# A change to a kernel

A Trainium2 kernel in Tile. Each change is traced through the code before it is run; then its result is given, and at the end why.

## The inputs

From the reference program:

~~~python
D_MODEL = 1024
BATCH = 1
SEQ = 1024
DEPTH = 1
D_MIX = D_MODEL
D_SSM = D_MIX // 2
D_ATTN = D_MIX // 2
SSM_GROUP_CH = 16
SSM_GROUPS = D_SSM // SSM_GROUP_CH
SSM_STATE = 64
HEAD_DIM = 64
N_HEADS = D_ATTN // HEAD_DIM
KV_HEADS = 2
Q_PER_KV = N_HEADS // KV_HEADS
WINDOW = 128
BLOCK = 128
D_PLE = 256
EPS = 1e-6
SPLIT_SIZES = (D_SSM, D_SSM, N_HEADS * HEAD_DIM, KV_HEADS * HEAD_DIM, KV_HEADS * HEAD_DIM, D_ATTN)
SPLIT_IDX = tuple(int(s) for s in np.cumsum(SPLIT_SIZES)[:-1])
D_IN = sum(SPLIT_SIZES)
kernel_name = "hymba_s5_swa_sink_alibi_layer"
_first_inputs = setup_inputs
_narrow_inputs = setup_inputs
~~~

The reference program's inputs, by name, type and shape:

~~~text
x: float32 [1, 1024, 1024]
p: float32 [1, 1, 1024, 256]
pre_norm_g: float32 [1, 1024]
w_in: float32 [1, 1024, 2304]
ssm_lam_re: float32 [1, 32, 64]
ssm_lam_im: float32 [1, 32, 64]
ssm_log_step: float32 [1, 32]
ssm_b_re: float32 [1, 32, 64, 16]
ssm_b_im: float32 [1, 32, 64, 16]
ssm_c_re: float32 [1, 32, 16, 64]
ssm_c_im: float32 [1, 32, 16, 64]
ssm_d: float32 [1, 512]
ssm_w_glu: float32 [1, 512, 512]
ssm_b_glu: float32 [1, 512]
attn_sinks: float32 [1, 8]
w_out: float32 [1, 1024, 1024]
post_norm_g: float32 [1, 1024]
pl_w_proj: float32 [1, 256, 1024]
pl_w_gate: float32 [1, 1024, 1024]
pl_b_gate: float32 [1, 1024]
~~~

## The kernel

This version passes the check below. Parts that the changes do not touch are left out, as marked.

~~~python
import math
from contextlib import ExitStack
from functools import partial
import numpy as np
import concourse.bass as bass
import concourse.tile as tile
from concourse import mybir
from concourse.masks import make_identity
F32 = mybir.dt.float32
F32R = mybir.dt.float32r
I32 = mybir.dt.int32
AF = mybir.ActivationFunctionType
ALU = mybir.AluOpType
AX = mybir.AxisListType
PSUM = bass.MemoryType.PSUM
DRAM = bass.MemoryType.DRAM
P = 128
D = 1024
T = 1024
KT = D // P
HALF = 512
G = 32
N = 64
PC = 16
CH = 8
NC = T // CH
EPS = 1e-6
HEADS = 8
NB = T // P
AHEAD = 20
BUFS = dict(t4=4, w_st=2, w_hi=4, w_lo=4, ta=2, mt=1, m=1, w=2, sw=2, qt=2, tz=2, co=2, si=2, u=2, e0=2, e1=1,
            coef=2, t7=2, stat=12, ps_mm=4, ps_tab=2, ps_w=1, ps_y=1)
MAGIC = 1.5 * 2.0**23
TWO_PI = 2.0 * math.pi
def _split_const(value, bits):
    m, e = math.frexp(value)
    return math.ldexp(math.floor(math.ldexp(m, bits)), e - bits)
PI_1 = _split_const(TWO_PI, 9)
PI_2 = _split_const(TWO_PI - PI_1, 11)
PI_3 = TWO_PI - PI_1 - PI_2
LN2_1 = _split_const(math.log(2.0), 11)
LN2_2 = math.log(2.0) - LN2_1
def layer_kernel(
    tc, x_in, xT, xS, pT, w_in, w_glu, w_out, w_gate, w_proj, vecs, sinks,
    lam_re, lam_im, log_step, bc, ssm_d, out,
):
    nc = tc.nc
    V, S, Q, PE = nc.vector, nc.scalar, nc.gpsimd, nc.tensor
    with ExitStack() as top:
        cp = top.enter_context(tc.tile_pool(name="const", bufs=1))
        mp = top.enter_context(tc.tile_pool(name="main", bufs=1))
        pp = top.enter_context(tc.tile_pool(name="psum", bufs=4, space=PSUM))
        dp = top.enter_context(tc.tile_pool(name="scratch", bufs=1, space=DRAM))
        w_in012 = [mp.tile([P, KT, P], F32, name="w_in012", tag="t4", bufs=BUFS["t4"]) for _ in range(3)]
        vec = cp.tile([P, 28], F32, name="vec")
        nc.scalar.dma_start(out=vec, in_=vecs)
        for i in range(3):
            nc.scalar.dma_start(out=w_in012[i][:, 0], in_=w_in[i][:, 0])
        ident = cp.tile([P, P], F32, name="ident")
        make_identity(nc, ident)
        g_pre, g_post = vec[:, 0:8], vec[:, 8:16]
        hb_gate = cp.tile([P, 8], F32, name="hb_gate")
        hb_glu = cp.tile([P, 4], F32, name="hb_glu")
        def t16(shape, dt, name):
            return mp.tile(shape, dt, name=name, tag="t16", bufs=7)
        def t4(shape, dt, name):
            return mp.tile(shape, dt, name=name, tag="t4", bufs=BUFS["t4"])
        def t2(shape, dt, name, tag):
            return mp.tile(shape, dt, name=name, tag=tag, bufs=BUFS[tag])
        def bank(tag, shape=(P, 512)):
            return pp.tile(list(shape), F32, name="ps_" + tag, tag=tag, bufs=BUFS["ps_" + tag])
        def split_to(hi, lo, t):
            S.activation(hi, t, AF.Copy)
            V.tensor_tensor(out=lo, in0=t, in1=hi.bitcast(F32), op=ALU.subtract)
        def load_part(hi, lo, src, ks, st=None):
            if st is None:
                st = t2([P, ks.stop - ks.start, P], F32, "w_st", "w_st")
            i = nc.sync.dma_start(out=st, in_=src[:, ks])
            split_to(hi, lo, st)
            return i
        w_last = []
        def load_split(src, kt):
            w = []
            for k in range(0, kt, 4):
                n = min(4, kt - k)
                hi = t2([P, n, P], F32R, "w_hi", "w_hi")
                lo = t2([P, n, P], F32R, "w_lo", "w_lo")
                w_last[:] = [load_part(hi, lo, src, slice(k, k + n))]
                w.append((hi, lo))
            return w
        def products(ps, w, act, ks, first=True, last=True):
            ah, al = act
            for n, (kw, ka) in enumerate(ks):
                wh, wl = (t[:, kw % 4, :] for t in w[kw // 4])
                f, l = first and n == 0, last and n == len(ks) - 1
                for h, o in enumerate(ps):
                    yield PE.matmul(o, lhsT=wh, rhs=ah(ka, h), start=f, stop=False)
                for h, o in enumerate(ps):
                    yield PE.matmul(o, lhsT=wh, rhs=al(ka, h), start=False, stop=False)
                for h, o in enumerate(ps):
                    yield PE.matmul(o, lhsT=wl, rhs=ah(ka, h), start=False, stop=l)
        def product(*args, **kw):
            for _ in products(*args, **kw):
                pass
        def by_half(tiles, n=4):
            return lambda k, h: tiles[k // n][:, k % n, h * HALF : (h + 1) * HALF]
        def over_partitions(sumsq, others):
            ps = bank("w")
            for t in range(8):
                PE.matmul(ps[:, t : t + 1], lhsT=sumsq[:, t * P : (t + 1) * P],
                          rhs=ones_col, start=True, stop=True)
                next(others, None)
            return ps[:, 0:8]
        def row_rstd(sums, name, between):
            v = cp.tile([P, 8], F32, name=name + "v")
            V.tensor_scalar(out=v, in0=sums, scalar1=1.0 / D, scalar2=EPS, op0=ALU.mult, op1=ALU.add)
            r = cp.tile([P, 8], F32, name=name + "r")
            V.tensor_scalar(out=r.bitcast(I32), in0=v.bitcast(I32), scalar1=-0.5, scalar2=float(0x5F3759DF), op0=ALU.mult, op1=ALU.add)
            V.tensor_scalar(out=v, in0=v, scalar1=-0.5, scalar2=None, op0=ALU.mult)
            e = cp.tile([P, 8], F32, name=name + "e")
            for _ in range(3):
                V.tensor_tensor(out=e, in0=r, in1=r, op=ALU.mult)
                V.tensor_tensor(out=e, in0=e, in1=v, op=ALU.mult)
                last = V.scalar_tensor_tensor(out=r, in0=e, scalar=1.5, in1=r, op0=ALU.add, op1=ALU.mult)
            if between:
                between(last)
            rb = t4([P, T], F32, name + "b")
            for h in range(2):
                pb = bank("yw"[h])
                for t in range(4):
                    PE.transpose(pb[:, t * P : (t + 1) * P],
                                 r[:, 4 * h + t : 4 * h + t + 1].broadcast_to([P, P]), ident)
                S.copy(out=rb[:, h * HALF : (h + 1) * HALF], in_=pb)
            return rb
        ones_col = cp.tile([P, 1], F32, name="ones_col")
        V.memset(ones_col, 1.0)
        S.activation(cp.tile([P, 1], F32, name="first"), ones_col, AF.Copy)
        V.tensor_scalar(out=hb_gate, in0=vec[:, 16:24], scalar1=0.5, scalar2=None, op0=ALU.mult)
        V.tensor_scalar(out=hb_glu, in0=vec[:, 24:28], scalar1=0.5, scalar2=None, op0=ALU.mult)
        x_hi = [t16([P, 4, T], F32R, f"x_hi{i}") for i in range(2)]
        x_lo = [t16([P, 4, T], F32R, f"x_lo{i}") for i in range(2)]
        xact = (by_half(x_hi), by_half(x_lo))
        x_st = t16([P, 4, T], F32, "x_st")
        x_sq = t16([P, 4, D], F32, "x_sq")
        sums = cp.tile([P, 8], F32, name="sums")
        def place(k):
            return (x_st if k < 4 else x_sq)[:, k % 4, :]
        def load_x(k, t=slice(0, T)):
            st, hi, lo = place(k)[:, t], x_hi[k // 4][:, k % 4, t], x_lo[k // 4][:, k % 4, t]
            i = nc.sync.dma_start(out=st, in_=xT[k * P : (k + 1) * P, t])
            S.activation(hi, st, AF.Copy, scale=g_pre[:, k : k + 1])
            V.scalar_tensor_tensor(out=lo, in0=st, scalar=g_pre[:, k : k + 1],
                                   in1=hi.bitcast(F32), op0=ALU.mult, op1=ALU.subtract)
            return i
        def square_x(t):
            sq = place(t)
            i = nc.sync.dma_start(out=sq, in_=x_in[t * P : (t + 1) * P, :])
            S.activation(sq, sq, AF.Square, accum_out=sums[:, t : t + 1])
            return i
        u_dr = [dp.tile([P, CH, NC], F32, name=f"u_dr{c}") for c in range(4)]
        y_dr = [dp.tile([P, CH, NC], F32, name=f"y_dr{c}") for c in range(4)]
        z_dr = [dp.tile([P, CH, NC], F32, name=f"z_dr{c}") for c in range(4)]
        def by_step(t):
            return t.rearrange("p (c j) -> p c j", j=CH)
        def evac_u(c, ps):
            u_sb = t4([P, CH, NC], F32, "u_sb")
            for h, o in enumerate(ps):
                V.tensor_tensor(
                    out=u_sb[:, :, h * 64 : (h + 1) * 64].rearrange("p j c -> p c j"),
                    in0=by_step(o), in1=by_step(rstd[:, h * HALF : (h + 1) * HALF]), op=ALU.mult)
            nc.sync.dma_start(out=u_dr[c], in_=u_sb)
        def psum_pair(tag="mm"):
            return [bank(tag) for _ in range(2)]
        warm = bank("y")
        for _ in range(21):
            PE.transpose(warm[:, 0:P], ident, ident)
        w012 = []
        for i in range(2):
            w012.append([(t2([P, 4, P], F32R, "w_hi", "w_hi"), t2([P, 4, P], F32R, "w_lo", "w_lo")) for _ in range(2)])
        w2 = t16([P, 2, KT, P], F32R, "w_2")
        w012.append([(w2[:, 0, 4 * i : 4 * i + 4], w2[:, 1, 4 * i : 4 * i + 4]) for i in range(2)])
        ps012 = [psum_pair(), psum_pair(), psum_pair("tab")]
        def load_w(i, a, b):
            hi, lo = (t[:, a % 4 : a % 4 + b - a] for t in w012[i][a // 4])
            st = w_in012[i][:, a:b]
            if a:
                nc.sync.dma_start(out=st, in_=w_in[i][:, a:b])
            split_to(hi, lo, st)
        with tc.manual_schedule(engines={mybir.EngineType.Activation, mybir.EngineType.DVE}):
            load_x(0, slice(0, HALF))
            load_w(0, 0, 1)
            load_w(1, 0, 1)
            load_w(2, 0, 1)
            load_x(0, slice(HALF, T))
            for i in range(3):
                load_w(i, 1, 4)
        for k in (1, 2, 3):
            early = load_x(k)
        for i in range(3):
            load_w(i, 4, KT)
        for k in range(4, KT):
            load_x(k)
        for t in range(8):
            loaded = square_x(t)
        def first_tiles(lo, hi):
            for h in range(2 if lo == 0 else 0):
                for i in range(3):
                    product([ps012[i][h]], w012[i], tuple(lambda k, _, f=f: f(k, h) for f in xact), [(0, 0)], last=False)
            for k in range(max(lo, 1), hi):
                for i in range(3):
                    product(ps012[i], w012[i], xact, [(k, k)], first=k == 0, last=k == KT - 1)
        chain, u_first = [], []
        with tc.manual_schedule(engines={mybir.EngineType.PE}):
            first_tiles(0, 4)
        def fourth_tile(ins):
            chain.append(ins)
            first_tiles(4, KT)
            with tc.high_priority():
                for ps in ps012:
                    u_sb = t4([P, CH, NC], F32, "u_sb")
                    for h, o in enumerate(ps):
                        S.copy(out=u_sb[:, :, h * 64 : (h + 1) * 64].rearrange("p j c -> p c j"), in_=by_step(o))
                    u_first.append(u_sb)
            w3.extend(load_split(w_in[3], KT))
            ps3.extend(psum_pair())
            product(ps3, w3, xact, [(k, k) for k in range(5)], last=False)
        w3, ps3 = [], []
        with tc.manual_schedule(engines={mybir.EngineType.PE}):
            with tc.high_priority():
                rstd = row_rstd(sums, "pre", fourth_tile)
            product(ps3, w3, xact, [(k, k) for k in range(5, KT)], first=False)
        with tc.high_priority():
            for c, u_sb in enumerate(u_first):
                V.tensor_tensor(out=u_sb, in0=u_sb, in1=rstd.rearrange("p (c j) -> p j c", j=CH), op=ALU.mult)
                nc.sync.dma_start(out=u_dr[c], in_=u_sb)
        def project(m):
            w = load_split(w_in[m], KT)
            ps = psum_pair()
            product(ps, w, xact, [(k, k) for k in range(KT)])
            return ps
        carved, carved_n = [], list(range(4))
        def small(shape, name):
            n = math.prod(shape[1:])
            if not carved or carved[1] + n > 512:
                carved[:] = [t2([P, 512], F32, "setup", ("co", "co", "si", "si")[carved_n.pop(0)]), 0]
            t = carved[0][:, carved[1] : carved[1] + n]
            carved[1] += n
            return t if len(shape) == 2 else t.rearrange("p (a b) -> p a b", b=shape[2])
        def kept(shape, name):
            return cp.tile(shape, F32, name=name)
        sgn = cp.tile([P, 1], F32, name="sgn")
        V.memset(sgn[0:64], -1.0)
        V.memset(sgn[64:128], 1.0)
        setup_loads = ExitStack()
        setup_loads.enter_context(tc.issue_after(early.ins))
        lam = small([P, 2, G], "lam")
        lst = small([P, G], "lst")
        for h in range(2):
            r = slice(64 * h, 64 * h + 64)
            nc.sync.dma_start(out=lam[r, 0, :], in_=lam_re)
            nc.sync.dma_start(out=lam[r, 1, :], in_=lam_im)
        nc.sync.dma_start(out=lst, in_=log_step.broadcast_to([P, G]))
        ddt = cp.tile([P, G], F32, name="ddt")
        nc.sync.dma_start(out=ddt, in_=ssm_d)
        setup_loads.close()
        def ts(o, i, s1, s2=None, op0=ALU.mult, op1=ALU.add):
            if s2 is None:
                V.tensor_scalar(out=o, in0=i, scalar1=s1, scalar2=None, op0=op0)
            else:
                V.tensor_scalar(out=o, in0=i, scalar1=s1, scalar2=s2, op0=op0, op1=op1)
        def tt(o, a, b, op):
            V.tensor_tensor(out=o, in0=a, in1=b, op=op)
        def stt(o, a, s, b, op0, op1):
            V.scalar_tensor_tensor(out=o, in0=a, scalar=s, in1=b, op0=op0, op1=op1)
        def exp_exact(x, n, name, minus_one=None):
            ts(x, x, -87.0, 88.0, ALU.max, ALU.min)
            t = small([P, n], name + "t")
            kf = small([P, n], name + "k")
            ts(t, x, 1.0 / math.log(2.0), MAGIC + 127.0)
            ts(kf, t, -(MAGIC + 127.0), None, ALU.add)
            V.tensor_scalar(out=t.bitcast(I32), in0=t.bitcast(I32), scalar1=23, scalar2=None,
                            op0=ALU.logical_shift_left)
            stt(x, kf, -LN2_1, x, ALU.mult, ALU.add)
            stt(x, kf, -LN2_2, x, ALU.mult, ALU.add)
            p = kf
            ts(p, x, 1.0 / 5040.0)
            for d in (720.0, 120.0, 24.0, 6.0, 2.0, 1.0):
                stt(p, p, 1.0 / d, x, ALU.add, ALU.mult)
            e = small([P, n], name + "e")
            stt(e, p, 1.0, t, ALU.add, ALU.mult)
            if minus_one is not None:
                tt(p, p, t, ALU.mult)
                stt(minus_one, t, -1.0, p, ALU.add, ALU.add)
            return e
        step = exp_exact(lst, G, "st")
        ab = small([P, 2, G], "ab")
        tt(ab, lam, step.unsqueeze(1).broadcast_to([P, 2, G]), ALU.mult)
        ea = small([P, 2, G], "ea")
        ts(ea[:, 0, :], ab[:, 0, :], 1.0)
        ts(ea[:, 1, :], ab[:, 0, :], float(CH))
        em1 = small([P, 2 * G], "em1")
        ee = exp_exact(ea.rearrange("p a g -> p (a g)"), 2 * G, "ex", em1)
        r8 = kept([P, G], "r8")
        V.tensor_copy(out=r8, in_=ee[:, G : 2 * G])
        NA = 8
        ang = small([P, NA, G], "ang")
        ts(ang[:, 0, :], ab[:, 1, :], 1.0)
        for j in range(NA - 1):
            ts(ang[:, 1 + j, :], ab[:, 1, :], float(CH * 2**j))
        rot = small([P, NA, G], "rot")
        ts(rot, ang, 1.0 / TWO_PI, MAGIC)
        ts(rot, rot, -MAGIC, None, ALU.add)
        for c in (PI_1, PI_2, PI_3):
            stt(ang, rot, -c, ang, ALU.mult, ALU.add)
        ts(ang, ang, -3.1415925, 3.1415925, ALU.max, ALU.min)
        sn = small([P, NA, G], "sn")
        S.activation(sn, ang, AF.Sin)
        cm = rot
        S.activation(cm, ang, AF.Sin, scale=0.5)
        tt(cm, cm, cm, ALU.mult)
        ts(cm, cm, -2.0)
        cs = small([P, NA, G], "cs")
        ts(cs, cm, 1.0, None, ALU.add)
        setup_rest = ExitStack()
        setup_rest.enter_context(tc.issue_after(chain[0].ins))
        L_re = kept([P, 9, G], "L_re")
        L_im = kept([P, 9, G], "L_im")
        V.memset(L_re[:, 0, :], 1.0)
        V.memset(L_im[:, 0, :], 0.0)
        tt(L_re[:, 1, :], ee[:, 0:G], cs[:, 0, :], ALU.mult)
        tt(L_im[:, 1, :], ee[:, 0:G], sn[:, 0, :], ALU.mult)
        f1 = small([P, G], "f1")
        f2 = small([P, G], "f2")
        co_re = small([P, G], "co_re")
        co_im = small([P, G], "co_im")
        num = small([P, G], "num")
        den = small([P, G], "den")
        tt(num, em1[:, 0:G], cs[:, 0, :], ALU.mult)
        tt(num, num, cm[:, 0, :], ALU.add)
        tt(den, lam[:, 0, :], lam[:, 0, :], ALU.mult)
        tt(f1, lam[:, 1, :], lam[:, 1, :], ALU.mult)
        tt(den, den, f1, ALU.add)
        V.reciprocal(out=den, in_=den)
        tt(f1, num, lam[:, 0, :], ALU.mult)
        tt(f2, L_im[:, 1, :], lam[:, 1, :], ALU.mult)
        tt(co_re, f1, f2, ALU.add)
        tt(co_re, co_re, den, ALU.mult)
        tt(f1, L_im[:, 1, :], lam[:, 0, :], ALU.mult)
        tt(f2, num, lam[:, 1, :], ALU.mult)
        tt(co_im, f1, f2, ALU.subtract)
        tt(co_im, co_im, den, ALU.mult)
        def cmul(o_re, o_im, a_re, a_im, b_re_, b_im_, shape, name):
            n = math.prod(shape[1:])
            def temp(tag):
                return t2([P, n], F32, name, tag).rearrange("p (a b) -> p a b", b=shape[2])
            t1, t2_, t3, t4_ = (temp(t) for t in ("qt", "qt", "w", "w"))
            tt(t1, a_re, b_re_, ALU.mult)
            tt(t2_, a_im, b_im_, ALU.mult)
            tt(t3, a_re, b_im_, ALU.mult)
            tt(t4_, a_im, b_re_, ALU.mult)
            tt(o_re, t1, t2_, ALU.subtract)
            tt(o_im, t3, t4_, ALU.add)
        def powers(lo, n, by):
            def b(t):
                return t[:, by : by + 1, :].broadcast_to([P, n, G])
            cmul(L_re[:, by + lo : by + lo + n, :], L_im[:, by + lo : by + lo + n, :],
                 L_re[:, lo : lo + n, :], L_im[:, lo : lo + n, :], b(L_re), b(L_im), [P, n, G], f"L{by}")
        powers(1, 1, 1)
        powers(1, 2, 2)
        powers(1, 4, 4)
        LB_re_, LB_im_ = (kept([P, G, CH], n) for n in ("LB_re", "LB_im"))
        LB_re, LB_im = (t.rearrange("p g k -> p k g") for t in (LB_re_, LB_im_))
        ts(LB_re[:, CH - 1, :], co_re, 1.0)
        ts(LB_im[:, CH - 1, :], co_im, 1.0)
        for n in (1, 2, 4):
            a, b = slice(CH - n, CH), slice(CH - 2 * n, CH - n)
            cmul(LB_re[:, b, :], LB_im[:, b, :], LB_re[:, a, :], LB_im[:, a, :],
                 L_re[:, n : n + 1, :].broadcast_to([P, n, G]), L_im[:, n : n + 1, :].broadcast_to([P, n, G]), [P, n, G], f"LB{n}")
        V.tensor_scalar(out=LB_re_, in0=LB_re_, scalar1=sgn[:, 0:1], scalar2=-1.0, op0=ALU.mult, op1=ALU.mult)
        ts(L_im, L_im, sgn[:, 0:1])
        setup_rest.close()
        nsn = sn
        ts(nsn, sn, sgn[:, 0:1])
        e0 = [t2([P, G, 16], F32, "e0", "e0") for _ in range(2)]
        e1 = t2([P, 2, G, 8], F32, "e1", "e1")
        e1 = [e1[:, 0], e1[:, 1]]
        for e, base, levels in ((e0, 1, 4), (e1, 5, 3)):
            Q.memset(e[0][:, :, 0:1], 1.0)
            Q.memset(e[1][:, :, 0:1], 0.0)
            V.tensor_copy(out=e[0][:, :, 1], in_=cs[:, base, :])
            V.tensor_copy(out=e[1][:, :, 1], in_=nsn[:, base, :])
            for l in range(1, levels):
                n = 2**l
                w_re = cs[:, base + l, :].unsqueeze(2).broadcast_to([P, G, n])
                w_im = nsn[:, base + l, :].unsqueeze(2).broadcast_to([P, G, n])
                cmul(e[0][:, :, n : 2 * n], e[1][:, :, n : 2 * n], e[0][:, :, 0:n], e[1][:, :, 0:n],
                     w_re, w_im, [P, G, n], f"e{base}_{l}")
        GB = 4
        WID = GB * NC
        def big(name, tag):
            return t2([P, WID], F32, name, tag)
        t7_dr = dp.tile([G // GB, GB, PC, 2 * CH, PC], F32, name="t7_dr")
        zero = t2([GB * PC, CH * PC], F32, "zero", "u")
        Q.memset(zero, 0.0)
        with tc.issue_after(loaded.ins):
            nc.sync.dma_start(out=t7_dr[:, :, :, 0:CH, :].rearrange("c g q k n -> (g q) c (k n)"),
                                in_=zero.unsqueeze(1).broadcast_to([GB * PC, G // GB, CH * PC]))
        last = cp.tile([P, PC], F32, name="last")
# ... lines 409 to 411 left out
        def of_in(L, c):
            return L[:, c * GB : c * GB + GB, :].unsqueeze(2).broadcast_to([P, GB, PC, CH])
        def of_out(L, c):
            return L[:, 1 : 1 + CH, c * GB : c * GB + GB].rearrange("p k g -> p g k").unsqueeze(3).broadcast_to([P, GB, CH, PC])
        def view_in(t):
            return t.rearrange("p (g q k) -> p g q k", k=CH, q=PC)
        def view_out(t):
            return t.rearrange("p (g k q) -> p g k q", k=CH, q=PC)
        def ev(t):
            return t.rearrange("p (g a b) -> p g a b", a=8, b=16)
        def per_in(b, n):
            return b["coef"][:, :, n, :].unsqueeze(3).broadcast_to([P, GB, PC, CH])
        def per_out(b, n):
            return b["coef"][:, :, n, :].unsqueeze(2).broadcast_to([P, GB, CH, PC])
        def inputs(b):
            c = b["c"]
            gs = slice(c * GB, (c + 1) * GB)
            U = b["U"] = t2([P, GB, NC], F32, "U", "u")
            nc.sync.dma_start(out=U, in_=u_dr[c // 2][(c % 2) * 64 : (c % 2) * 64 + 64].rearrange("(g q) j c -> (q j) g c", q=PC))
            coef = b["coef"] = t2([P, GB, 4, PC], F32, "coef", "coef")
            with tc.issue_after(loaded.ins):
                nc.sync.dma_start(out=coef, in_=bc[:, gs])
            t1, mt = big("t1", "ta"), big("mt", "mt")
            b["mt"] = mt
# ... lines 436 to 443 left out
        def into_states(b):
            c, U, coef, m, mt = (b[n] for n in ("c", "U", "coef", "m", "mt"))
            gs = slice(c * GB, (c + 1) * GB)
            w = b["w"] = big("w", "w")
            ps = bank("w")
# ... lines 449 to 463 left out
            for g in range(GB):
                nc.sync.dma_start(out=bass.AP(tensor=t7_dr.tensor, offset=o + g * PC * n + n - PC, ap=[[n, PC], [-PC, CH], [1, PC]]), in_=t7[:, g, :])
            for g in range(GB):
                nc.sync.dma_start(out=tz[:, g * P : (g + 1) * P],
                                  in_=bass.AP(tensor=t7_dr.tensor, offset=o + g * PC * n + CH * PC, ap=[[n, PC], [-PC, CH], [1, P]]))
            a, qt = big("t2", "ta"), big("qt", "qt")
# ... lines 470 to 473 left out
        def phases(b):
            gs = slice(b["c"] * GB, (b["c"] + 1) * GB)
            co, si = b["co"], b["si"] = big("co", "co"), big("si", "si")
            def a_(t):
                return t[:, gs, :].unsqueeze(3).broadcast_to([P, GB, 8, 16])
            def b_(t):
                return t[:, gs, :].unsqueeze(2).broadcast_to([P, GB, 8, 16])
# ... lines 481 to 488 left out
        swaps = []
        def swapped(src, queue):
            dst = big("sw", "sw")
            queue.dma_start(out=dst[0:64], in_=src[64:128])
            swaps.append(queue.dma_start(out=dst[64:128], in_=src[0:64]))
            return dst
        def scan(b):
            w, w2, co, si, c = (b[n] for n in ("w", "w2", "co", "si", "c"))
            tt(w, w, co, ALU.mult)
            tt(w2, w2, si, ALU.mult)
            tt(w, w, w2, ALU.add)
            s = b["s"] = big("s", "w")
            for g in range(GB):
                V.tensor_tensor_scan(out=s[:, g * NC : (g + 1) * NC],
                                     data0=r8[:, c * GB + g : c * GB + g + 1].broadcast_to([P, NC]),
                                     data1=w[:, g * NC : (g + 1) * NC], initial=0.0, op0=ALU.mult, op1=ALU.add)
            b["s2"] = swapped(s, nc.sync)
        def outputs(b, behind):
            s, s2, co, si, c, U, tz, qt = (b[n] for n in ("s", "s2", "co", "si", "c", "U", "tz", "qt"))
# ... lines 508 to 521 left out
            for g in range(GB):
                r = (c % 2) * 64 + g * PC
                b["stored"] = nc.sync.dma_start(out=y_dr[c // 2][r : r + PC].rearrange("q i c -> i q c"), in_=y[:, g, :])
        def scaled(ps, t, scale=1.0):
            for h, o in enumerate(ps):
                hs = slice(h * HALF, (h + 1) * HALF)
                V.scalar_tensor_tensor(out=t[:, hs], in0=o, scalar=scale, in1=rstd[:, hs], op0=ALU.mult, op1=ALU.mult)
            return t
        def project_k():
            t = scaled(project(8), t4([P, T], F32, "k_f"))
            for kv in range(2):
                rows = slice(64 * kv, 64 * kv + 64)
                split_to(kk_hi[rows, kv, :], kk_lo[rows, kv, :], t[rows])
        def copy_k(kv, part):
            rows, other = slice(64 * kv, 64 * kv + 64), slice(64 - 64 * kv, 128 - 64 * kv)
            nc.sync.dma_start(out=part[other, kv, :].bitcast(F32), in_=part[rows, kv, :].bitcast(F32))
        def project_v():
            vt = scaled(project(9), t4([P, T], F32, "v_f"))
            for half in range(2):
                ps = bank("tab")
                for b in range(4):
                    PE.transpose(ps[:, b * P : (b + 1) * P], vt[:, (4 * half + b) * P : (4 * half + b + 1) * P], ident)
                S.copy(out=v_f[:, half * HALF : (half + 1) * HALF], in_=ps)
            V.tensor_tensor(out=v_step[:, P:T], in0=v_f[:, P:T], in1=v_f[:, 0 : T - P], op=ALU.subtract)
        def project_q(m):
            ps = project(14 + m)
            for h, o in enumerate(ps):
                hs = slice(h * HALF, (h + 1) * HALF)
                V.tensor_tensor(out=q_f[:, m, hs], in0=o, in1=rstd[:, hs], op=ALU.mult)
        def project_z_attn(m):
            t = scaled(project(10 + m), t4([P, T], F32, "z_half"), 0.5)
            z = z_att[:, m, :]
            S.activation(z, t, AF.Tanh)
            V.scalar_tensor_tensor(out=z, in0=z, scalar=1.0, in1=t, op0=ALU.add, op1=ALU.mult)
        def project_z_ssm(m):
            t = t4([P, CH, NC], F32, "z_half")
            for h, o in enumerate(project(4 + m)):
                hs = slice(h * HALF, (h + 1) * HALF)
                V.scalar_tensor_tensor(out=t[:, :, h * 64 : (h + 1) * 64].rearrange("p i c -> p c i"),
                                       in0=o.rearrange("p (c i) -> p c i", i=CH), scalar=0.5,
                                       in1=rstd[:, hs].rearrange("p (c i) -> p c i", i=CH), op0=ALU.mult, op1=ALU.mult)
            z = t4([P, CH, NC], F32, "z_tanh")
            S.activation(z, t, AF.Tanh)
            V.scalar_tensor_tensor(out=z, in0=z, scalar=1.0, in1=t, op0=ALU.add, op1=ALU.mult)
            nc.sync.dma_start(out=z_dr[m], in_=z)
        kk = t16([P, 2, 2, T], F32R, "kk")
        kk_hi, kk_lo = kk[:, 0], kk[:, 1]
        v_f = cp.tile([P, T], F32, name="v_f")
        v_step = cp.tile([P, T], F32, name="v_step")
# ... lines 571 to 582 left out
        for c, b in enumerate(batch):
            with tc.high_priority(offset=AHEAD):
                following = batch[c + 1] if c + 1 < len(batch) else None
                if following:
                    inputs(following)
# ... lines 588 to 597 left out
        own = cp.tile([P, P], I32, name="own")
# ... lines 599 to 603 left out
        V.copy_predicated(out=dist, mask=own, data=near)
        bias = [t2([P, 4, P], F32, "bias", "e0") for _ in range(2)]
        for h in range(HEADS):
            V.tensor_scalar(out=bias[h // 4][:, h % 4, :], in0=dist, scalar1=-8.0 * 2.0 ** (-(h + 1)), scalar2=None, op0=ALU.mult)
        sink = cp.tile([P, HEADS], F32, name="sink")
        nc.sync.dma_start(out=sink, in_=sinks.broadcast_to([P, HEADS]))
        V.tensor_scalar(out=sink, in0=sink, scalar1=-1.0, scalar2=None, op0=ALU.mult)
        own_t = cp.tile([P, P], F32, name="own_t")
        Q.memset(own_t, 1.0)
        Q.affine_select(out=own_t, in_=own_t, compare_op=ALU.is_ge, fill=0.0, base=0, pattern=[[1, P]], channel_multiplier=-1)
        def queries(b):
            qs = slice(b * P, (b + 1) * P)
            hi = t2([P, 4, P], F32R, "bq_hi", ("mt", "tz")[b % 2])
            lo = t2([P, 4, P], F32R, "bq_lo", ("m", "sw")[b % 2])
            split_to(hi, lo, q_f[:, :, qs])
            st = [t2([P, 4, P], F32R, "bq", t) for t in ("u", "si")]
            for kv in range(2):
                rows, other = slice(64 * kv, 64 * kv + 64), slice(64 - 64 * kv, 128 - 64 * kv)
                nc.gpsimd.dma_start(out=st[kv][rows].bitcast(F32), in_=hi[rows].bitcast(F32))
                nc.gpsimd.dma_start(out=st[kv][other].bitcast(F32), in_=lo[rows].bitcast(F32))
            return st
        def stat(name):
            return t2([P, 4], F32, name, "stat")
        class Unit:
            def __init__(self, i):
                self.b, self.half = divmod(i, 2)
                self.qs = slice(self.b * P, (self.b + 1) * P)
                self.ms = slice(2 * self.half, 2 * self.half + 2)
            def scores(self):
                b = self.b
# ... lines 634 to 661 left out
            def exponents(self):
                self.sm = stat("sm")
                for m in range(4):
                    S.activation(self.sc[:, m, :], self.sc[:, m, :], AF.Exp, bias=self.mx[:, m : m + 1], scale=-1.0,
                                 accum_out=self.sm[:, m : m + 1])
            def normalized(self):
                sc, sm = self.sc, self.sm
                V.reciprocal(out=sm, in_=sm)
                for m in range(4):
                    if self.half:
                        S.activation(sc[:, m, 0:P], sc[:, m, 0:P], AF.Copy, scale=sm[:, m : m + 1])
                    else:
                        V.tensor_scalar(out=sc[:, m, 0:P], in0=sc[:, m, 0:P], scalar1=sm[:, m : m + 1], scalar2=None, op0=ALU.mult)
            def transposed(self):
                pt = self.pt = bank("wy"[self.half])
                for m in range(4):
                    PE.transpose(pt[:, m * P : (m + 1) * P], self.sc[:, m, 0:P], ident)
                self.p = t2([P, 4, P], F32, "p", "ta")
                self.moved = S.copy(out=self.p, in_=pt.rearrange("p (m q) -> p m q", m=4))
            def parted(self):
                if self.b:
                    self.own = t2([P, 4, P], F32, "p_own", "qt")
                    V.tensor_tensor(out=self.own, in0=self.pt.rearrange("p (m q) -> p m q", m=4),
                                    in1=own_t.unsqueeze(1).broadcast_to([P, 4, P]), op=ALU.mult)
            def values(self):
                pv = self.pv = bank("wy"[self.half], (P, 2, P))
                parts = [(v_f, self.b - 1, self.p), (v_step, self.b, self.own)] if self.b else [(v_f, 0, self.p)]
                for n, (v, kb, p) in enumerate(parts):
                    for kv in range(2):
                        cols = slice(kb * P + 64 * kv, kb * P + 64 * kv + 64)
                        PE.matmul(pv[64 * kv : 64 * kv + 64], lhsT=v[:, cols], rhs=p[:, 2 * kv : 2 * kv + 2, :],
                                  start=n == 0, stop=n == len(parts) - 1)
            def gated(self):
                V.tensor_tensor(out=q_f[:, self.ms, self.qs], in0=self.pv, in1=z_att[:, self.ms, self.qs], op=ALU.mult)
        HC = CH // 2
        pieces = {}
        def at(n, f, *args):
            pieces.setdefault(n, []).append(partial(f, *args))
        ssm_end = batch[-1]
        def behind(i):
            return tc.issue_after(i.ins) if i else ExitStack()
        class SsmGate:
            def __init__(self, m, n):
                self.m = m
                at(n - 3, self.load)
                for k in range(KT):
                    at(n + k, self.multiply, k)
                for i, f in enumerate((self.scale, self.tanh, self.store)):
                    at(n + KT + i, f)
            def load(self):
                self.w = load_split(w_in[4 + self.m], KT)
            def multiply(self, k):
                if k == 0:
                    self.ps = psum_pair()
                product(self.ps, self.w, xact, [(k, k)], first=k == 0, last=k == KT - 1)
            def scale(self):
                t = self.t = t4([P, CH, NC], F32, "z_half")
                for h, o in enumerate(self.ps):
                    hs = slice(h * HALF, (h + 1) * HALF)
                    V.scalar_tensor_tensor(out=t[:, :, h * 64 : (h + 1) * 64].rearrange("p i c -> p c i"),
                                           in0=o.rearrange("p (c i) -> p c i", i=CH), scalar=0.5,
                                           in1=rstd[:, hs].rearrange("p (c i) -> p c i", i=CH), op0=ALU.mult, op1=ALU.mult)
            def tanh(self):
                self.z = t4([P, CH, NC], F32, "z_tanh")
                with behind(self.m == 3 and ssm_end["gelu"]):
                    S.activation(self.z, self.t, AF.Tanh)
            def store(self):
                V.scalar_tensor_tensor(out=self.z, in0=self.z, scalar=1.0, in1=self.t, op0=ALU.add, op1=ALU.mult)
                with behind(self.m == 3 and ssm_end["stored"]):
                    nc.sync.dma_start(out=z_dr[self.m], in_=self.z)
        class Glu:
            def __init__(self, hf, m, n):
                self.hf, self.m = hf, m
                at(n - 3, self.load)
                at(n - 1, self.load_gates)
                for k in range(2):
                    at(n + k, self.multiply, k)
                for i, f in enumerate((self.tanh, self.gate, self.split)):
                    at(n + 2 + i, f)
            def load(self):
                self.w = t2([P, 4, P], F32, "w_glu", "w_hi")
                with behind((self.hf, self.m) > (0, 1) and glu_in["last"]):
                    nc.sync.dma_start(out=self.w, in_=w_glu[self.m])
            def load_gates(self):
                self.zt = t4([P, 2, HALF], F32, "z_th")
                with behind(glu_in["last"]):
                    nc.sync.dma_start(out=self.zt[:, 0].rearrange("p (i c) -> p i c", i=HC), in_=z_dr[self.m][:, HC * self.hf : HC * self.hf + HC, :])
            def multiply(self, n):
                if n == 0:
                    self.ps = bank("mm")
                for k in (2 * n, 2 * n + 1):
                    PE.matmul(self.ps, lhsT=self.w[:, k, :], rhs=glu_in["y"][:, self.hf, k, :], start=k == 0, stop=k == 3)
            def tanh(self):
                S.activation(self.zt[:, 1], self.ps, AF.Tanh, bias=hb_glu[:, self.m : self.m + 1], scale=0.5)
            def gate(self):
                z, th = self.zt[:, 0], self.zt[:, 1]
                V.scalar_tensor_tensor(out=th, in0=th, scalar=1.0, in1=glu_in["y"][:, self.hf, self.m, :], op0=ALU.add, op1=ALU.mult)
                V.scalar_tensor_tensor(out=th, in0=th, scalar=0.5, in1=z, op0=ALU.mult, op1=ALU.mult)
            def split(self):
                hs = slice(self.hf * HALF, (self.hf + 1) * HALF)
                split_to(glu_out[0][:, self.m, hs], glu_out[1][:, self.m, hs], self.zt[:, 1])
        glu_in, glu_out = {}, []
        def load_y():
            y = glu_in["y"] = t16([P, 2, 4, HALF], F32, "y_all")
            for c, hf in [(c, hf) for c in range(4) for hf in range(2)]:
                with behind(swaps[-1]):
                    glu_in["last"] = nc.sync.dma_start(out=y[:, hf, c, :].rearrange("p (i c) -> p i c", i=HC), in_=y_dr[c][:, HC * hf : HC * hf + HC, :])
        n = 0
        for m in range(2, 4):
# ... lines 771 to 773 left out
        for hf in range(2):
            if hf == 0:
                at(n, lambda: glu_out.extend(t16([P, 4, T], F32R, f"m_{i}") for i in ("hi", "lo")))
            for m in range(4):
                Glu(hf, m, n)
                n += 2
        mixed = [None] * 2
        class OutHalf:
            def __init__(self, m, ns):
                self.m = m
                at(ns[0] - 3, self.load)
                for k, n in enumerate(ns):
                    at(n, self.multiply, k)
                at(ns[-1] + 1, self.store)
            def load(self):
                self.w = load_split(w_out[self.m][:, 0:4], 4)
            def multiply(self, k):
                if k == 0:
                    self.ps = psum_pair()
                product(self.ps, self.w, (by_half([glu_out[0]]), by_half([glu_out[1]])), [(k, k)], first=k == 0, last=k == 3)
            def store(self):
                if self.m % 4 == 0:
                    mixed[self.m // 4] = t16([P, 4, T], F32, "mixed")
                for h, o in enumerate(self.ps):
                    S.copy(out=mixed[self.m // 4][:, self.m % 4, h * HALF : (h + 1) * HALF], in_=o)
        for m in range(KT):
            OutHalf(m, [n, n + 1, n + 2, n + 6 + m] if m < 2 else range(n, n + 4))
            n += (3, 5)[m] if m < 2 else 4
        def run_pieces(lo, hi):
            for n in range(lo, hi):
                for f in pieces.get(n, ()):
                    f()
# ... lines 806 to 825 left out
        FIRST = 3
        def per_layer(m):
            if m < FIRST:
                w = load_split(w_proj[m], 2)
            else:
                w = [tuple(wp[:, n, m - FIRST] for n in range(2))]
            ps = psum_pair("tab" if m % 3 == 1 else "mm")
            yield from products(ps, w, (by_half([pt[:, 0]]), by_half([pt[:, 1]])), [(0, 0), (1, 1)])
            for o in ps:
                t = t2([P, HALF], F32, "pls", ("si", "u", "e0", "co", "tz", "qt", "w", "sw")[m])
                S.copy(out=t, in_=o)
                pls.append(t)
        pt = t16([P, 2, 2, T], F32R, "pt")
        for k in range(2):
            t = t4([P, T], F32, "p_st")
            nc.sync.dma_start(out=t, in_=pT[k * P : (k + 1) * P, :])
            split_to(pt[:, 0, k, :], pt[:, 1, k, :], t)
        for m in range(FIRST):
            for _ in per_layer(m):
# ... lines 845 to 849 left out
        for b in range(NB):
            qs = slice(b * P, (b + 1) * P)
            split_to(a_hi[:, :, qs], a_lo[:, :, qs], q_f[:, :, qs])
        wp = t16([P, 2, KT - FIRST, 2, P], F32R, "wp")
        for a, b in ((FIRST, 6), (6, KT)):
            st = t4([P, b - a, 2, P], F32, "wp_st")
            nc.sync.dma_start(out=st, in_=w_proj[a:b].rearrange("m p k n -> p m k n"))
            split_to(wp[:, 0, a - FIRST : b - FIRST], wp[:, 1, a - FIRST : b - FIRST], st)
        last_unit.close()
        sumsq = t4([P, T], F32, "sumsq2")
        aact = (by_half([a_hi]), by_half([a_lo]))
        for m in range(KT):
# ... lines 862 to 865 left out
            for h, o in enumerate(ps):
                hs = slice(h * HALF, (h + 1) * HALF)
                def half(t):
                    return t.rearrange("p (j c) -> p j c", j=CH)[:, :, 64 * h : 64 * h + 64]
# ... lines 870 to 878 left out
        for i in range(2):
            load_part(*w2[i], w_gate[2], slice(4 * i, 4 * i + 4))
        w_first = [load_split(w_gate[m], KT) for m in range(2)] + [w2]
        h_hi, h_lo = zip(*[[t16([P, 4, T], F32R, f"h_{n}{i}") for n in ("hi", "lo")] for i in range(2)])
        hact = (by_half(h_hi), by_half(h_lo))
        lows = []
        def make_h(k):
            x2 = t4([P, T], F32, "x2")
            nc.sync.dma_start(out=x2, in_=xS[k * P : (k + 1) * P, :])
            for t in [slice(0, HALF), slice(HALF, T)] if k == 0 else [slice(0, T)]:
                hk = mixed[k // 4][:, k % 4, t]
                with ExitStack() as after:
# ... lines 891 to 893 left out
                sum2 = V.tensor_tensor(out=hk, in0=hk, in1=x2[:, t], op=ALU.add)
                hi, lo = h_hi[k // 4][:, k % 4, t], h_lo[k // 4][:, k % 4, t]
                S.activation(hi, hk, AF.Copy)
                low = V.tensor_tensor(out=lo, in0=hk, in1=hi.bitcast(F32), op=ALU.subtract)
            lows.append(low)
            return sum2
        def finish(m, o, h, a=0, n=HALF):
            hs = slice(h * HALF + a, h * HALF + a + n)
            t = t2([P, HALF], F32, "o_t", "ta")[:, 0:n]
            S.activation(t, o, AF.Tanh, bias=hb_gate[:, m : m + 1], scale=0.5)
            V.scalar_tensor_tensor(out=t, in0=t, scalar=1.0, in1=pls[2 * m + h][:, a : a + n], op0=ALU.add, op1=ALU.mult)
            V.scalar_tensor_tensor(out=t, in0=t, scalar=0.5, in1=mixed[m // 4][:, m % 4, hs], op0=ALU.mult, op1=ALU.add)
            nc.sync.dma_start(out=out[m * P : (m + 1) * P, hs], in_=t)
        with tc.manual_schedule(engines={mybir.EngineType.PE}):
            others = (s for m in range(FIRST, KT) for s in per_layer(m))
            def some(n):
                for _ in range(n):
                    next(others)
# ... lines 912 to 929 left out
        for m in range(3, KT):
            w = load_split(w_gate[m], KT)
            ps = psum_pair("tab" if m % 3 == 2 else "mm")
            if m < KT - 1:
# ... lines 934 to 936 left out
                continue
            for h, a, n in ((0, 0, HALF), (1, 0, HALF // 2), (1, HALF // 2, HALF // 2)):
                o = ps[h] if a == 0 else bank("tab")
                piece = tuple(lambda k, _, f=f: f(k, h)[:, a : a + n] for f in hact)
# ... lines 941 to 943 left out
def _blocks(w, kt):
    k, m = w.shape
    return np.ascontiguousarray(w.reshape(kt, P, m // P, P).transpose(2, 1, 0, 3))
def _pairs(a, axis):
    a = np.moveaxis(a, axis, 0)
    a = a.reshape((2, 4, 64) + a.shape[1:]).swapaxes(0, 1).reshape(a.shape)
    return np.moveaxis(a, 0, axis)
def kernel(x, p, pre_norm_g, w_in, ssm_lam_re, ssm_lam_im, ssm_log_step, ssm_b_re, ssm_b_im,
# ... lines 952 to 955 left out
    def c(a):
        return np.ascontiguousarray(a)
    x, p, w_in = np.asarray(x), np.asarray(p), np.asarray(w_in)[0]
    u, zs, q, k, v, za = np.split(w_in, [512, 1024, 1536, 1664, 1792], axis=1)
    w_in = np.concatenate([u, zs, k, v, _pairs(za, 1), _pairs(q, 1)], axis=1)
    wo = np.asarray(w_out)[0]
    wo = np.concatenate([wo[:512], _pairs(wo[512:], 0)], axis=0)
    def steps(a):
        return c(a.reshape(-1, NC, CH).transpose(0, 2, 1).reshape(-1, T))
    def cols(a):
        return np.asarray(a)[0].reshape(-1, P).T
    b_re, b_im = (np.asarray(a)[0].transpose(1, 0, 2) for a in (ssm_b_re, ssm_b_im))
    c_re, c_im = (np.asarray(a)[0].transpose(2, 0, 1) for a in (ssm_c_re, ssm_c_im))
    ins = {
        "x": c(x[0]), "xT": c(x[0].T), "xS": steps(x[0].T), "pT": steps(p[0, 0].T),
        "w_in": _blocks(w_in, 8), "w_glu": _blocks(np.asarray(ssm_w_glu)[0], 4),
        "w_out": _blocks(wo, 8), "w_gate": _blocks(np.asarray(pl_w_gate)[0], 8),
        "w_proj": _blocks(np.asarray(pl_w_proj)[0], 2),
        "vecs": c(np.concatenate([cols(pre_norm_g), cols(post_norm_g), cols(pl_b_gate), cols(ssm_b_glu)], axis=1)),
        "sinks": c(np.asarray(attn_sinks)),
        "lam_re": c(np.asarray(ssm_lam_re)[0].T), "lam_im": c(np.asarray(ssm_lam_im)[0].T),
# ... lines 977 to 981 left out
    args = [nc.dram_tensor("in_" + n, a.shape, mybir.dt.from_np(a.dtype), kind="ExternalInput").ap() for n, a in ins.items()]
    out = nc.dram_tensor("out_T", (D, T), F32, kind="ExternalOutput").ap()
# ... lines 984 to 988 left out
~~~

## The check

Each version is built for the chip and then run in the instruction-level simulator with its race detector on. The run must end, and the outputs must be finite and agree with the reference within bounds. A version can fail by a data race, a semaphore race, a deadlock, NaN or inf, wrong values, a read of memory that it has not written, or a refusal by the build. The simulator fills memory that was never written with NaN and refuses most reads of bytes that still belong to an earlier tile. Tile gives a tile its slot at its first write; tiles of one tag take their slots in the order in which the code first writes them, while other ready work may be reordered; a deadlock over slots is found when the kernel is built.

## Change 1, to the kernel above

~~~diff
--- before.py
+++ after.py
@@ -53,9 +53,6 @@
         dp = top.enter_context(tc.tile_pool(name="scratch", bufs=1, space=DRAM))
         w_in012 = [mp.tile([P, KT, P], F32, name="w_in012", tag="t4", bufs=BUFS["t4"]) for _ in range(3)]
         vec = cp.tile([P, 28], F32, name="vec")
-        nc.scalar.dma_start(out=vec, in_=vecs)
-        for i in range(3):
-            nc.scalar.dma_start(out=w_in012[i][:, 0], in_=w_in[i][:, 0])
         ident = cp.tile([P, P], F32, name="ident")
         make_identity(nc, ident)
         g_pre, g_post = vec[:, 0:8], vec[:, 8:16]
@@ -135,8 +132,6 @@
         ones_col = cp.tile([P, 1], F32, name="ones_col")
         V.memset(ones_col, 1.0)
         S.activation(cp.tile([P, 1], F32, name="first"), ones_col, AF.Copy)
-        V.tensor_scalar(out=hb_gate, in0=vec[:, 16:24], scalar1=0.5, scalar2=None, op0=ALU.mult)
-        V.tensor_scalar(out=hb_glu, in0=vec[:, 24:28], scalar1=0.5, scalar2=None, op0=ALU.mult)
         x_hi = [t16([P, 4, T], F32R, f"x_hi{i}") for i in range(2)]
         x_lo = [t16([P, 4, T], F32R, f"x_lo{i}") for i in range(2)]
         xact = (by_half(x_hi), by_half(x_lo))
@@ -145,12 +140,16 @@
         sums = cp.tile([P, 8], F32, name="sums")
         def place(k):
             return (x_st if k < 4 else x_sq)[:, k % 4, :]
-        def load_x(k, t=slice(0, T)):
+        def bring_x(k, t, queue):
+            return queue.dma_start(out=place(k)[:, t], in_=xT[k * P : (k + 1) * P, t])
+        def split_x(k, t=slice(0, T)):
             st, hi, lo = place(k)[:, t], x_hi[k // 4][:, k % 4, t], x_lo[k // 4][:, k % 4, t]
-            i = nc.sync.dma_start(out=st, in_=xT[k * P : (k + 1) * P, t])
             S.activation(hi, st, AF.Copy, scale=g_pre[:, k : k + 1])
             V.scalar_tensor_tensor(out=lo, in0=st, scalar=g_pre[:, k : k + 1],
                                    in1=hi.bitcast(F32), op0=ALU.mult, op1=ALU.subtract)
+        def load_x(k):
+            i = bring_x(k, slice(0, T), nc.sync)
+            split_x(k)
             return i
         def square_x(t):
             sq = place(t)
@@ -180,24 +179,37 @@
         w2 = t16([P, 2, KT, P], F32R, "w_2")
         w012.append([(w2[:, 0, 4 * i : 4 * i + 4], w2[:, 1, 4 * i : 4 * i + 4]) for i in range(2)])
         ps012 = [psum_pair(), psum_pair(), psum_pair("tab")]
-        def load_w(i, a, b):
+        def bring_w(a, b):
+            for i in range(3):
+                nc.sync.dma_start(out=w_in012[i][:, a:b], in_=w_in[i][:, a:b])
+        def split_w(i, a, b):
             hi, lo = (t[:, a % 4 : a % 4 + b - a] for t in w012[i][a // 4])
-            st = w_in012[i][:, a:b]
-            if a:
-                nc.sync.dma_start(out=st, in_=w_in[i][:, a:b])
-            split_to(hi, lo, st)
+            split_to(hi, lo, w_in012[i][:, a:b])
+        halves = [slice(0, HALF), slice(HALF, T)]
+        bring_x(0, halves[0], nc.sync)
+        nc.sync.dma_start(out=vec, in_=vecs)
+        bring_w(0, 1)
+        bring_x(0, halves[1], nc.scalar)
+        bring_w(1, 2)
+        bring_x(1, slice(0, T), nc.sync)
+        bring_w(2, 4)
         with tc.manual_schedule(engines={mybir.EngineType.Activation, mybir.EngineType.DVE}):
-            load_x(0, slice(0, HALF))
-            load_w(0, 0, 1)
-            load_w(1, 0, 1)
-            load_w(2, 0, 1)
-            load_x(0, slice(HALF, T))
+            split_x(0, halves[0])
             for i in range(3):
-                load_w(i, 1, 4)
-        for k in (1, 2, 3):
+                split_w(i, 0, 1)
+            split_x(0, halves[1])
+            for i in range(3):
+                split_w(i, 1, 2)
+            split_x(1)
+            for i in range(3):
+                split_w(i, 2, 4)
+        for k in (2, 3):
             early = load_x(k)
+        bring_w(4, KT)
+        V.tensor_scalar(out=hb_gate, in0=vec[:, 16:24], scalar1=0.5, scalar2=None, op0=ALU.mult)
+        V.tensor_scalar(out=hb_glu, in0=vec[:, 24:28], scalar1=0.5, scalar2=None, op0=ALU.mult)
         for i in range(3):
-            load_w(i, 4, KT)
+            split_w(i, 4, KT)
         for k in range(4, KT):
             load_x(k)
         for t in range(8):
~~~

### Trace

1. The diff, hunk by hunk.
   - Hunk 1 removes four `nc.scalar.dma_start` calls: `vec`, and slice `[:, 0]` of the three `w_in012` tiles (tag `t4`, 4 slots).
   - Hunk 2 removes the two DVE writes of `hb_gate` and `hb_glu` at this place.
   - Hunk 3 splits `load_x(k, t)` into `bring_x(k, t, queue)`, `split_x(k, t)` and a one-argument `load_x(k)`. Buffers: `x_st`, `x_sq`, `x_hi`, `x_lo`, all tag `t16` with 7 slots.
   - Hunk 4 replaces `load_w` by `bring_w(a, b)` and `split_w(i, a, b)`. It adds `halves`, issues seven groups of loads ahead of the manual block, extends that block to weight tiles 0 to 3 and x tiles 0 and 1, and re-adds the `hb_` writes lower down. No PSUM bank, pool size or explicit semaphore changes.

2. `vec`: is it read before it is written? `g_pre, g_post = vec[:, 0:8], vec[:, 8:16]` only forms views. The first instruction that reads its bytes is `S.activation(hi, st, AF.Copy, scale=g_pre[:, k : k + 1])` inside `split_x(0, halves[0])`. In program order `nc.sync.dma_start(out=vec, in_=vecs)` stands before it, so the dependency tracker sees a read after a write and places a wait on the DMA. The same holds for the DVE read in `split_x`, and for `vec[:, 16:24]` and `vec[:, 24:28]`, now after `bring_w(4, KT)`. The removed scalar-queue load leaves no other writer of `vec`, and none is needed.

3. `hb_gate` and `hb_glu`: who reads them between the old and the new place? `hb_glu` is read by `Glu.tanh`, `hb_gate` by `finish`, both far below. No printed line between uses either. They are single tiles of `const` with their own names, so a later first write moves no other tile's slot. Both operands stay fp32 in SBUF on DVE. Closed.

4. `w_in012` coverage over the KT = 8 tiles. `bring_w(0,1)`, `(1,2)`, `(2,4)`, `(4,8)` fill [0], [1], [2,3], [4..7] for i = 0, 1, 2: all eight, each once. `split_w` is called on the same four ranges.
   - `t[:, a % 4 : a % 4 + b - a]` gives 0:1, 1:2, 2:4 of `w012[i][0]`, and for a = 4 gives 0:4 of `w012[i][1]`.
   - For i = 2 the pair is `w2[:, 0, 4*i : 4*i+4]` and its low part; slices 0:1, 1:2, 2:4 and 0:4 stay inside 4.
   - Shapes: `w_in012[i][:, 0:1]` is [128, 1, 128] and so is `w_in[i][:, 0:1]`; `_blocks` yields [m, P, kt, P], so source and destination agree.
   Each `split_to` has its source written above it: `bring_w(2, 4)` precedes the manual block and `bring_w(4, KT)` precedes the last loop.

5. x coverage. Tile 0: columns 0:512 on sync, columns 512:1024 on `nc.scalar`. Tile 1: the whole width on sync. Tiles 2 and 3: `load_x`. Tiles 4 to 7: `load_x`. `split_x` runs on 0 (two halves), 1, 2, 3, 4 to 7. `place(0)` is `x_st[:, 0, :]`, tile 7 is `x_sq[:, 3, :]`. All eight are both brought and split once. The scale column `g_pre[:, k : k + 1]` and the expression for `lo` are unchanged, so the values are the same.

6. Do the two halves of tile 0, on different queues, race? They write disjoint columns of `x_st`. The Trainium skill's DMA page says neither one engine nor one queue orders two DMAs, and that only the full semaphore count shows the data landed. The readers are `split_x(0, halves[0])` and `split_x(0, halves[1])`, each depending on the DMA that wrote its columns, and Tile generates those waits. Later `square_x(0)` overwrites `x_st[:, 0, :]` by a sync DMA; it follows the reads of both halves in program order, so it is held as a write after read. Closed by the dependency tracking of `sq = place(t)`.

7. Can the scalar-queue DMA deadlock with the manual block? It is traced before the block and waits on no data; `x_st` already has its slot from `bring_x(0, halves[0], nc.sync)`. In the block the Activation order is: x0 first half, w 0 (three), x0 second half, w 1 (three), x1, w 2:4 (three). Every DMA these need is traced before the block, and none of those DMAs depends on an instruction of the block. The edge from the scalar DMA to x0's second half points forward, so no cycle arises even though both sit on the Activation engine. DVE's part of each split needs the matching `hi` from Activation, and Activation waits for no DVE result in the block. No cycle.

8. Slot order.
   - `t4`: first writes are `w_in012[0]`, `[1]`, `[2]` by `bring_w(0, 1)`, with no other `t4` write ahead. The next are three `u_sb` in `fourth_tile`, then `rb`. The first `u_sb` has slot four; the others wait for release after `split_w(i, 4, KT)`, which depends on nothing made by `fourth_tile`.
   - `t16`: first writes are `x_st`, `x_hi0`, `x_lo0`, `w_2`, then `x_sq`, `x_hi1`, `x_lo1`. That is 7 of 7 slots, the same order as in the old code, where `load_x(0, ...)` preceded `load_w(2, 0, 1)`.
   - `w_hi` and `w_lo`: `w012[0][0]`, `w012[1][0]`, then `w012[0][1]`, `w012[1][1]`; 4 of 4 slots, unchanged.

9. The PE block: `first_tiles(0, 4)` reads x tiles 0 to 3 and weight slices 0 to 3. All are split above it: tiles 2 and 3 by `load_x`, slices 1 and 2:4 in the manual block. `first_tiles(4, KT)` reads what `split_w(i, 4, KT)` and `load_x(4..7)` made. The start and stop flags and the banks `mm` and `tab` are untouched.

10. Returned handles. `early` was the DMA of tile 3 after `(1, 2, 3)`; after `(2, 3)` it is still tile 3, since `load_x` returns `i` from `bring_x`, which returns the DMA. It is on sync, as are the loads under `tc.issue_after(early.ins)`. `bring_w(4, KT)` now follows it on sync and waits for no setup load. `loaded` comes from the unchanged `square_x`.

11. Stale names: does any printed line call `load_w` or pass a column range to `load_x`? None does; the remaining calls are `load_x(k)`. `halves` is a new name, and no printed line assigns it again. Some lines of `inputs`, `into_states`, `outputs`, `phases` and others are left out, and nothing is inferred from them.

12. Space: no tile is added or enlarged. The new scalar DMA moves [128, 512] fp32 from DRAM to SBUF, legal for that queue.

13. Weighing: no fault was found. The riskiest new access is the load of x tile 0's second half on the scalar queue, consumed inside a manually ordered Activation block; `split_x(0, halves[1])`, traced after it, closes it with a tracked dependency and no return edge. The forecast is a pass, with the remaining doubt in how the scheduler treats the block and in lines left out.

Verdict before the run: it passes the check (chance of passing: 92 in 100).

### Result

The version passed the check. It also gave the right result on a Trainium2 chip.

## Why change 1 passed

A near version read memory that it had not written, or went out of bounds:

~~~text
RuntimeError: Attempt to read data for sbuf tensor vec_69 (id: 9) accessed memory that's uninitialized
~~~

From that version to this one:

~~~diff
--- before.py
+++ after.py
@@ -133,6 +133,4 @@
         V.memset(ones_col, 1.0)
         S.activation(cp.tile([P, 1], F32, name="first"), ones_col, AF.Copy)
-        V.tensor_scalar(out=hb_gate, in0=vec[:, 16:24], scalar1=0.5, scalar2=None, op0=ALU.mult)
-        V.tensor_scalar(out=hb_glu, in0=vec[:, 24:28], scalar1=0.5, scalar2=None, op0=ALU.mult)
         x_hi = [t16([P, 4, T], F32R, f"x_hi{i}") for i in range(2)]
         x_lo = [t16([P, 4, T], F32R, f"x_lo{i}") for i in range(2)]
@@ -209,4 +207,6 @@
             early = load_x(k)
         bring_w(4, KT)
+        V.tensor_scalar(out=hb_gate, in0=vec[:, 16:24], scalar1=0.5, scalar2=None, op0=ALU.mult)
+        V.tensor_scalar(out=hb_glu, in0=vec[:, 24:28], scalar1=0.5, scalar2=None, op0=ALU.mult)
         for i in range(3):
             split_w(i, 4, KT)
~~~

Change 1 takes `nc.scalar.dma_start(out=vec, in_=vecs)` from the top and loads `vec` later, by `nc.sync.dma_start(out=vec, in_=vecs)` ahead of the manual block. Every reader of `vec` must therefore be traced below that line. Tile orders a read after the writes traced before it; a write traced later gives the read nothing to wait for.

The readers most easily left behind were the two DVE writes of `hb_gate` and `hb_glu`, which read `vec[:, 16:24]` and `vec[:, 24:28]`. They stood right after the `first` activation, and the old early load protected them there. In this version they follow `bring_w(4, KT)`, below the new load, so each waits for that DMA. The scale `g_pre[:, k : k + 1]` in `split_x` is also read below it.

The near version differs only in leaving those two lines in the old place. Its message, uninitialized memory in "sbuf tensor vec_69", names the tile they read. It does not name the reading instruction, but the two versions differ only in where these two lines stand, so the read is one of theirs.

The rule comes from the code's order, Tile's dependency tracking and the message.

The trace in hindsight. The forecast was right. Steps 2 and 3 decided it: step 2 places all reads of `vec`, the two slices included, after the sync load, and step 3 shows that no printed line needs `hb_gate` or `hb_glu` earlier. The near version's run confirms that this order matters. No step that the verdict rests on is false. Step 1 is loose where it says that hunk 4 extends the manual block to weight tiles 0 to 3: the old block already split those, by `load_w(i, 0, 1)` for each of the three matrices and `load_w(i, 1, 4)`, and only x tile 1 is new in it. The recounts hold: eight x tiles, eight weight tiles for each of three matrices, 7 of 7 `t16` slots, 4 of 4 `w_hi` and `w_lo` slots. The pass settles the doubt of step 13 about the manual block and the scalar-queue load for this build, and the chip result was right. Step 11 set left-out lines aside without a guess.

To carry over. When a load into a shared constant tile is moved down in a Tile kernel, list every reader of every slice of that tile and check that each is traced below the new load, small setup instructions far from the main use included.
